# A change to a kernel

A Trainium2 kernel in Tile. Each change is traced through the code before it is run; then its result is given, and at the end why.

## The inputs

From the reference program:

~~~python
D_MODEL = 1024
BATCH = 1
SEQ = 512
DEPTH = 2
CHUNK = 64
Q_BLOCK = 128
PLE_DIM = 256
D_FF = 2816
CONV_DIM = 512
CONV_GROUPS = 8
CONV_K = 3
N_HEADS = 8
NOPE_DIM = 128
ROPE_DIM = 64
V_DIM = 128
Q_LORA = 384
KV_LORA = 256
ROPE_THETA = 10000.0
EPS = 1e-6
QK_DIM = NOPE_DIM + ROPE_DIM
ATTN_SCALE = QK_DIM ** -0.5
IN_SPLITS = (CONV_DIM, CONV_DIM, CONV_DIM, Q_LORA, KV_LORA, ROPE_DIM, D_MODEL, D_MODEL)
IN_COLS = sum(IN_SPLITS)
kernel_name = "hybrid_conv_mla_macaron_ple_trunk"
_drawn_inputs = setup_inputs
def setup_inputs(seed: int = 0) -> dict:
    key = jax.random.key(seed)
    ks = jax.random.split(key, 24)
    f32 = jnp.float32
    def w(k, shape, fan_in):
        return jax.random.normal(k, shape, f32) * (fan_in ** -0.5)
    def gain(k, shape):
        return 1.0 + 0.05 * jax.random.normal(k, shape, f32)
    x = jax.random.normal(ks[0], (BATCH, SEQ, D_MODEL), f32)
    p = jax.random.normal(ks[1], (DEPTH, BATCH, SEQ, PLE_DIM), f32)
    offset = jax.random.randint(ks[2], (BATCH, 1), 0, 4096, dtype=jnp.int32)
    positions = offset + jnp.arange(SEQ, dtype=jnp.int32)[None, :]
    return {
        "x": x,
        "p": p,
        "positions": positions,
        "ffn1_norm": gain(ks[3], (DEPTH, D_MODEL)),
        "ffn1_w_gu": w(ks[4], (DEPTH, D_MODEL, 2 * D_FF), D_MODEL),
        "ffn1_w_down": w(ks[5], (DEPTH, D_FF, D_MODEL), D_FF),
        "mix_norm": gain(ks[6], (DEPTH, D_MODEL)),
        "w_in": w(ks[7], (DEPTH, D_MODEL, IN_COLS), D_MODEL),
        "conv_w": w(ks[8], (DEPTH, CONV_K, CONV_DIM), CONV_K),
        "w_conv_out": w(ks[9], (DEPTH, CONV_DIM, D_MODEL), CONV_DIM),
        "q_norm": gain(ks[10], (DEPTH, Q_LORA)),
        "kv_norm": gain(ks[11], (DEPTH, KV_LORA)),
        "w_uq": w(ks[12], (DEPTH, Q_LORA, N_HEADS * QK_DIM), Q_LORA),
        "w_ukv": w(ks[13], (DEPTH, KV_LORA, N_HEADS * (NOPE_DIM + V_DIM)), KV_LORA),
        "w_mla_out": w(ks[14], (DEPTH, N_HEADS * V_DIM, D_MODEL), N_HEADS * V_DIM),
        "w_o": w(ks[15], (DEPTH, D_MODEL, D_MODEL), D_MODEL),
        "ffn2_norm": gain(ks[16], (DEPTH, D_MODEL)),
        "ffn2_w_gu": w(ks[17], (DEPTH, D_MODEL, 2 * D_FF), D_MODEL),
        "ffn2_w_down": w(ks[18], (DEPTH, D_FF, D_MODEL), D_FF),
        "ple_norm": gain(ks[19], (DEPTH, D_MODEL)),
        "w_ple_gate": w(ks[20], (DEPTH, D_MODEL, D_MODEL), D_MODEL),
        "w_ple_proj": w(ks[21], (DEPTH, PLE_DIM, D_MODEL), PLE_DIM),
        "final_norm": gain(ks[22], (D_MODEL,)),
    }
def setup_inputs(seed=0):
    import zlib
    import numpy as np
    out = dict(_drawn_inputs(seed))
    spreads = {}
    factors = {'q_norm': 8.0, 'kv_norm': 8.0, 'ple_norm': 5.139}
    for name, (base, spread) in spreads.items():
        noise = np.random.default_rng([zlib.crc32(name.encode()), seed]).standard_normal(out[name].shape)
        drawn = base * np.exp(spread * noise) if base else spread * noise
        out[name] = __import__('jax').numpy.asarray(drawn.astype(out[name].dtype))
    for name, factor in factors.items():
        out[name] = (out[name] * factor).astype(out[name].dtype)
    return out
~~~

## The kernel

This version passes the check below. Parts that the changes do not touch are left out, as marked.

~~~python
import math
from contextlib import ExitStack, nullcontext
import concourse.bass as bass
import concourse.tile as tile
from concourse import mybir
from concourse._compat import with_exitstack
from concourse.masks import make_identity
F32 = mybir.dt.float32
F32R = mybir.dt.float32r
I32 = mybir.dt.int32
AF = mybir.ActivationFunctionType
ALU = mybir.AluOpType
AX = mybir.AxisListType
P = 128
# ... lines 15 to 17 left out
ROPE = 64
VD = 128
EPS = 1e-6
# ... lines 21 to 27 stand in the diff
    def __init__(self, nc, src, sp, wp):
        self.nc, self.src, self.sp, self.wp = nc, src, sp, wp
        self.halves = []
        self.tiles = None
        self.ahead = []
    def buffer(self, name):
        return self.sp.tile([P, 1024], F32, tag="st", name=name)
    def raw(self, tiles, step=1024, between=(), first=None):
        i = len(self.halves)
        self.halves.append(tiles)
        st = self.buffer(f"st{i}")
# ... lines 39 to 43 left out
    def load_ahead(self, between, first=None):
        tiles = []
        self.ahead.append((tiles, self.raw(tiles, 512, between, first), 512))
    def split(self, src, step=1024):
        i = self.n_split = getattr(self, "n_split", -1) + 1
        hi = self.wp.tile([P, 1024], F32R, tag="wh", name=f"wh{i}")
        lo = self.wp.tile([P, 1024], F32R, tag="wl", name=f"wl{i}")
        for c in range(0, 1024, step):
            w = slice(c, c + step)
            if i == c == 0:
                self.nc.vector.tensor_copy(hi[:, w], src[:, w])
            else:
                self.nc.scalar.copy(hi[:, w], src[:, w])
            last = self.nc.vector.tensor_tensor(lo[:, w], src[:, w], hi[:, w].bitcast(F32), ALU.subtract)
        self.last_split = last.ins
        return hi, lo
    def close(self):
        self.tiles = None
    def fill(self):
        return 0 if self.tiles is None else len(self.tiles) % 8
# ... lines 64 to 67 left out
    def get(self, *tiles):
        c = self.fill()
        assert self.fits(len(tiles))
        if c == 0:
            if self.ahead:
                self.tiles, st, step = self.ahead.pop(0)
            else:
                self.tiles = []
                st, step = self.raw(self.tiles), 1024
            self.hi, self.lo = self.split(st, step)
        self.tiles += tiles
        w = slice(c * P, (c + len(tiles)) * P)
        return self.hi[:, w], self.lo[:, w]
# ... lines 81 to 86 left out
    def kept(self, tiles, buffer):
        res = []
        st = self.raw(tiles)
        for c in range(0, 1024, 512):
            hi, lo = buffer(f"kh{c}", F32R), buffer(f"kl{c}", F32R)
            self.nc.scalar.copy(hi, st[:, c:c + 512])
            self.nc.vector.tensor_tensor(lo, st[:, c:c + 512], hi.bitcast(F32), ALU.subtract)
            res.append((hi, lo))
        return res
    def wide(self, name, l, k, f):
        return [(name, l, k * P, f * 512 + i * P) for i in range(4)]
# ... lines 98 to 105 stand in the diff
        W = self.W
# ... lines 107 to 128 stand in the diff
    for i, tiles in enumerate(halves):
        for j, (name, l, r, c) in enumerate(tiles):
            a = arrays[name][l]
            cs = (c,) if isinstance(c, int) else c
# ... lines 133 to 137 left out
def trunk_kernel(ctx, tc, dims, x, p, positions, gains, rope_c, final_row, weights, out):
    nc = tc.nc
    S, D, DEPTH, PD, DFF, CONV, QL, KL = dims
    KD = D // P
    NT = S // P
    assert S == 512
    cp = ctx.enter_context(tc.tile_pool(name="cp", bufs=1))
    gp = ctx.enter_context(tc.tile_pool(name="gp", bufs=N_BIG))
    sp = ctx.enter_context(tc.tile_pool(name="sp", bufs=N_RAW))
# ... lines 147 to 162 stand in the diff
            return nc.vector.tensor_tensor(lo, src, hi.bitcast(F32), ALU.subtract)
        else:
            nc.scalar.activation(hi, src, AF.Copy, scale=scale)
            return nc.vector.scalar_tensor_tensor(lo, src, scale, hi.bitcast(F32), ALU.mult, ALU.subtract)
    def mm3(ps, w, v, first, last):
        (wh, wl), (vh, vl) = w, v
        nc.tensor.matmul(ps, wh, vh, start=first, stop=False)
        nc.tensor.matmul(ps, wh, vl, start=False, stop=False)
        nc.tensor.matmul(ps, wl, vh, start=False, stop=last)
    def proj(tiles, vs, name, ps=None):
        ps = PS(name) if ps is None else ps
        o = ps[:, :vs[0][0].shape[1]]
# ... lines 175 to 182 stand in the diff
                for ps, (wh, _) in zip(pss, ws):
                    nc.tensor.matmul(ps, wh, vh, start=True, stop=False)
                for ps, (_, wl) in zip(pss, ws):
                    nc.tensor.matmul(ps, wl, vh, start=False, stop=False)
                for ps, (wh, _) in zip(pss, ws):
                    nc.tensor.matmul(ps, wh, vl, start=False, stop=False)
                continue
            for ps, w in zip(pss, ws):
                mm3(ps, w, (vh, vl), k == 0, k == len(vs) - 1)
        return pss
    ones = cp.tile([P, P], F32R, tag="ones", name="ones")
# ... lines 194 to 204 left out
    for nm, layers, width in (("ffn1", DEPTH, D), ("mix", DEPTH, D), ("ffn2", DEPTH, D), ("ple", DEPTH, D),
                              ("q", DEPTH, QL), ("kv", DEPTH, KL), ("conv", 3 * DEPTH, CONV)):
# ... lines 207 to 210 left out
    def gain(nm, l, k):
        c = col_at[nm, l] + k
        return cols[:, c:c + 1]
    h = [cp.tile([P, S], F32, tag=f"h{k}", name=f"h{k}") for k in range(KD)]
    class Squares:
        def __init__(self, name):
            self.name, self.acc = name, None
        def add(self, t):
            w = t.shape[1]
            if self.acc is None:
                self.acc = G(self.name + "acc")[:, :w]
                nc.scalar.activation(self.acc, t, AF.Square)
                return
            sq = G(self.name + "sq")[:, :w]
            nc.scalar.activation(sq, t, AF.Square)
# ... lines 226 to 234 stand in the diff
        nc.scalar.activation(r, ps, AF.Abs_reciprocal_sqrt, scale=1.0 / n, bias=eps_t)
        nc.scalar.activation(t, r, AF.Square)
        nc.scalar.activation(ms, ps, AF.Identity, scale=1.0 / n, bias=eps_t)
# ... lines 238 to 265 stand in the diff
                    nc.vector.memset(t[j][:, :pt_z[j]].bitcast(F32), 0.0)
            out.append(t)
        return out
    cosT = cp.tile([P, S], F32, tag="cosT", name="cosT")
    sinT = cp.tile([P, S], F32, tag="sinT", name="sinT")
    def rotary():
# ... lines 272 to 287 left out
        for n_, c_ in ((big, c2[0] * 2 ** 15), (big, c2[1] * 2 ** 15), (sml, c2[0]), (big, c2[2] * 2 ** 15), (sml, c2[1]),
                       (big, c2[3] * 2 ** 15), (sml, c2[2]), (big, c2[4] * 2 ** 15), (sml, c2[3])):
# ... lines 290 to 298 left out
        nc.scalar.activation(sinT, ang, AF.Sin, scale=rc[:, 1:2])
    class Halved:
        def __init__(self, nm, l, name):
# ... lines 302 to 307 stand in the diff
        def own(self, j, xs, parts=False):
            H = S // 2
            left, right = slice(0, H), slice(H, S)
            x, t = G(f"{self.name}x{j}"), G(f"{self.name}t{j}")
            nc.scalar.mul(x, h[j], gain(self.nm, self.l, j))
            nc.vector.tensor_tensor(t[:, left], x[:, right], x[:, left], ALU.subtract)
# ... lines 314 to 320 stand in the diff
            H = S // 2
            left, right = slice(0, H), slice(H, S)
            k = j + KD // 2
            x, t, th, tl, parts = self.half.pop(j)
            y, u = G(f"{self.name}y{j}"), G(f"{self.name}u{j}")
            x_ins = nc.scalar.mul(y, h[k], gain(self.nm, self.l, k))
            nc.vector.tensor_tensor(t[:, right], y[:, right], x[:, right], ALU.subtract)
            nc.vector.tensor_tensor(u[:, left], t[:, right], x[:, left], ALU.add)
# ... lines 329 to 383 stand in the diff
        W.close()
        acts = {}
        ys = Halved(nm, l, name)
        n_whole = 4 if first else 0 if early > 2 else 2
        n0 = n_whole // 2
        def finish(n, f, c, src, t):
            i = 2 * n + f
            at = slice(c * H, (c + 1) * H)
            nc.vector.tensor_tensor(t, src, r[:, at].unsqueeze(1).to_broadcast([P, 2, H]), ALU.mult)
            nc.scalar.activation(t[:, 0, :], t[:, 0, :], AF.Silu)
            whole = i in acts
            if not whole:
                acts[i] = G(f"{name}an{i}")
            nc.vector.tensor_tensor(acts[i][:, at], t[:, 1, :], t[:, 0, :], ALU.mult)
# ... lines 398 to 404 stand in the diff
            if n_whole == 0:
                if j < 0:
                    ys.own(k, xs, True)
                elif j < early:
                    ys.other(j, xs)
                if k == KD - 2:
                    for n, j in ((0, 1), (0, 5), (1, 1)):
                        sevens.split(n, j)
# ... lines 413 to 444 stand in the diff
            ps = PS(f"{name}pd{f0}_{m}") if ps is None else ps
            for f in range(f0, f1):
                mm3(ps, W.get((nm + "_w_down", l, f * P, m * P)), acts[f], first_ and f == f0, last and f == f1 - 1)
            if last:
# ... lines 449 to 490 stand in the diff
            for o, i in ((a, a + 32), (a + 32, a)):
                nc.scalar.copy(t2[o:o + 32, :], src[i:i + 32, :])
        nc.vector.tensor_tensor(t1, src, cos, ALU.mult)
# ... lines 494 to 496 left out
    def mixer(l):
        name = f"m{l}"
        W.close()
        xs, acc = normed("mix", l, name)
        o_b, o_c, o_v = 0, CONV, 2 * CONV
        o_q = 3 * CONV
        o_kv = o_q + QL
        o_kr = o_kv + KL
# ... lines 505 to 511 stand in the diff
                t = G(f"{name}{nm}t{k}")
                nc.vector.tensor_tensor(t, ps, r, ALU.mult)
                ts.append(t)
                sq.add(t)
            return ts, sq.parts()
        def lat_norm(ts, acc, nm, scale=1.0):
            rl = rms(acc, len(ts) * P, name + nm, scale)
# ... lines 519 to 525 stand in the diff
            if k % 4 == 0:
                wa, wb = W.halves_of(*kr_cols[k:k + 4])
            t = slice(k % 4 * P, (k % 4 + 1) * P)
            nc.tensor.matmul(pkr, wa[:, t], vh, start=k == 0, stop=False)
# ... lines 530 to 537 left out
        qt = lat_scale(lat_in(o_q, QL, "q"), "q")
        kvt = lat_norm(*kvt, "kv")
        krt = rope(krn, cosT, sinT, name + "kr")
        ys = Halved("mix", l, name)
# ... lines 542 to 567 stand in the diff
            nc.vector.tensor_tensor(t, src, r[:, at].unsqueeze(1).to_broadcast([P, 2, S // 2]), ALU.mult)
            for w in range(2):
                i = 4 * n + 2 * f + w
                if gates[i] is None:
                    gates[i] = G(f"{name}g{i}")
                nc.scalar.activation(gates[i][:, at], t[:, w, :], AF.Sigmoid)
# ... lines 574 to 579 stand in the diff
                self.heads = (2 * pr, 2 * pr + 1)
                self.turned, self.q2, self.kn, self.qn, self.v = None, {}, {}, {}, None
            def q_rope(self):
                ps = proj(W.col("w_uq", l, tuple(hd * (NOPE + ROPE) + NOPE for hd in self.heads), QL), qc, self.n + "qr")
                self.turned = rope(ps, cosT, sinT, self.n + "qr")
# ... lines 585 to 598 left out
            def values(self):
                vs = []
# ... lines 601 to 612 left out
            def keys_queries(self, turned=None):
                last = W.pairs_fit(2, 10)
# ... lines 615 to 621 left out
                    if t == 0 and turned:
                        turned()
# ... lines 624 to 648 stand in the diff
            e = [G(f"{n}e{i}") for i in range(3)]
            e = [e[0][:, :P], e[1][:, :2 * P], e[0][:, P:], e[2]]
            sm = ep.tile([P, 16], F32, tag="sm", name=n + "sm")
            (qh, ql), (kh, kl), q2 = qk.qn[t], qk.kn[t], qk.q2[t]
            for i in range(NT):
                q = slice(i * P, (i + 1) * P)
                n_ = max(2, i + 1) * P
# ... lines 656 to 678 left out
        def mix_v(pr, t, qk):
            n = f"{name}o{pr}{t}"
            ps = PS(n + "av")
            for j in range(NT):
                vh, vl = qk.v[j // 2]
                c = (j % 2) * 256 + t * VD
                o = ps[:, S - pt_h[j].shape[1]:]
# ... lines 686 to 692 stand in the diff
            if k0 == 0:
                mla_ps.append(PS(f"{name}mop{m}"))
# ... lines 695 to 727 left out
        for m in range(KD):
            mla_part(m, N_HEADS - 2 if m < 3 else 0, N_HEADS)
            t = m_b[m]
# ... lines 731 to 736 stand in the diff
    def ple_parts(l, name):
        pt = []
        for k in range(PD // P):
            t = G(f"{name}pi{k}")
            nc.sync.dma_start(out=t, in_=p[l, k * P:(k + 1) * P, :])
            pt.append(split(t, f"{name}p{k}"))
        return pt
# ... lines 744 to 750 stand in the diff
            g = rp.tile([P, S], F32, tag="w", name=f"{name}g{m}")
            nc.vector.tensor_tensor(g, pg, r, ALU.mult)
            nc.scalar.activation(g, g, AF.Sigmoid)
# ... lines 754 to 760 stand in the diff
            if m == 1:
                r = rms(acc, D, name)
                add(0)
            if m >= 1:
                add(m)
    def rms_cols(ss, n, name, bias=None):
        fr = cp.tile([P, 16], F32, tag=name, name=name)
        ms, r, t = (fr[:, 4 * j:4 * j + n] for j in range(3))
        first = nc.scalar.activation(r, ss, AF.Abs_reciprocal_sqrt, scale=1.0 / D, bias=eps_t if bias is None else bias)
        nc.vector.tensor_scalar(ms, ss, 1.0 / D, EPS if bias is None else bias, ALU.mult, ALU.add)
        nc.vector.tensor_tensor(t, r, r, ALU.mult)
        nc.vector.scalar_tensor_tensor(t, t, -0.5, ms, ALU.mult, ALU.mult)
        nc.vector.scalar_tensor_tensor(r, t, 1.5, r, ALU.add, ALU.mult)
# ... lines 774 to 779 stand in the diff
        for f in range(NF):
            nc.sync.dma_start(out=rows[f], in_=final_row[:, f * 512:(f + 1) * 512].to_broadcast([P, 512]))
# ... lines 782 to 788 left out
        def all_tokens(w_name, f, vs, nm, after=None):
            pss = [PS(f"{name}{nm}{f}_{t}") for t in range(NT)]
# ... lines 791 to 813 left out
        sums = cp.tile([P, 4 * NT], F32, tag="sums", name="sums")
        done = {}
        def add(t, f, ps, at=slice(0, 512), part=None):
            g = G(f"{name}g{t}_{f}")[:, at]
            w = at.stop - at.start
            gate = nc.scalar.activation(g, ps[:, :w], AF.Sigmoid, scale=r[:, t:t + 1])
# ... lines 820 to 836 left out
        def scaled_by_act(t, f, rt, dma):
            nc.scalar.activation(hg[t], hg[t], AF.Copy, scale=rt)
# ... lines 839 to 845 stand in the diff
        kept, tiles = [], sum((W.wide("w_ple_gate", l, k, 1) for k in range(KD)), [])
        def between(k):
# ... lines 848 to 856 left out
        pss = all_tokens("w_ple_gate", 0, xs, "pg", between)
        r, _ = rms_cols(between.ss[:, :NT], NT, name + "r")
# ... lines 859 to 867 left out
        for t in range(NT):
            n = 2 if t == NT - 1 else 1
            H = 512 // n
            for i in range(n):
                at = slice(i * H, (i + 1) * H)
# ... lines 873 to 909 left out
def kernel(**inputs):
# ... lines 911 to 915 left out
    S, D = x.shape[1:]
    DEPTH, PD = ins["p"].shape[0], ins["p"].shape[3]
# ... lines 918 to 936 left out
    args = [nc.dram_tensor(n, a.shape, mybir.dt.from_np(a.dtype), kind="ExternalInput").ap()
            for n, a in arrays.items()]
    args.append(nc.dram_tensor("in_weights", (n_halves, P, 8 * P), F32, kind="ExternalInput").ap())
    out = nc.dram_tensor("out_0", (S, D), F32, kind="ExternalOutput").ap()
    with tile.TileContext(nc) as tc:
        halves = trunk_kernel(tc, dims, *args, out)
    assert sum(len(t) for t in halves) == n_tiles and len(halves) <= n_halves
# ... lines 944 to 946 left out
~~~

## The check

Each version is built for the chip and then run in the instruction-level simulator with its race detector on. The run must end, and the outputs must be finite and agree with the reference within bounds. A version can fail by a data race, a semaphore race, a deadlock, NaN or inf, wrong values, a read of memory that it has not written, or a refusal by the build. The simulator fills memory that was never written with NaN and refuses most reads of bytes that still belong to an earlier tile. Tile gives a tile its slot at its first write; tiles of one tag take their slots in the order in which the code first writes them, while other ready work may be reordered; a deadlock over slots is found when the kernel is built. The race detector takes semaphore waits and drains, with what follows from them, as order. Queue order serves between TensorE's matmuls and transposes, except in the row-tile case below; on another engine it does not order a compute instruction's write after an earlier compute instruction's read, whatever the distance. It also counts as data races, when nothing orders them, two engines on one PSUM bank and 32-partition quadrant, reads included; two matmuls from different row tiles of one tiling mode into one bank and quadrant; and two Pool instructions in which different Q7 cores both read or both write the same 16 partitions, the cores being counted from each operand's start partition. A wait on an engine's compute instruction covers its earlier compute instructions. Most reads of SBUF or PSUM bytes last written under another tensor's name are refused, padding included.

## Change 1, to the kernel above

~~~diff
--- before.py
+++ after.py
@@ -21,7 +21,8 @@
 ROPE_THETA = 10000.0
 SCALE = float((NOPE + ROPE) ** -0.5)
 TWO_PI_PARTS = (6.28125, 0.001922607421875, 1.2695789337158203e-05, 3.958120942115784e-09, 1.0231815394945443e-11)
-N_BIG = 60
+N_BIG = 44
+N_PAIR = 8
 N_RAW = 10
 N_WH = 4
 class Stream:
@@ -98,8 +99,8 @@
     def col(self, name, l, c, rows, r0=0):
         return [(name, l, r0 + k * P, c) for k in range(rows // P)]
 class Quad:
-    def __init__(self, W, quarters):
-        self.W = W
+    def __init__(self, W, quarters, early):
+        self.W, self.early = W, early
         for q in ("a11", "a21", "a22", "a12"):
             setattr(self, q, W.raw(quarters[q]))
     def part(self, j):
@@ -107,22 +108,34 @@
         tt = W.nc.vector.tensor_tensor
         if j == 1:
             return W.split(self.a11)
-        if j == 5:
-            self.s = W.buffer("s")
-            tt(self.s, self.a21, self.a22, ALU.add)
-            return W.split(self.s)
         if j == 2:
             return W.split(self.a12)
-        if j == 6:
-            tt(self.s, self.s, self.a11, ALU.subtract)
-            return W.split(self.s)
+        if j == 4:
+            return W.split(self.a22)
         if j == 3:
             tt(self.a12, self.a12, self.s, ALU.subtract)
             return W.split(self.a12)
-        if j == 7:
+        if self.early:
+            if j == 5:
+                self.s = W.buffer("s")
+                tt(self.s, self.a21, self.a22, ALU.add)
+                return W.split(self.s)
+            if j == 6:
+                tt(self.s, self.s, self.a11, ALU.subtract)
+                return W.split(self.s)
             tt(self.a11, self.a11, self.a21, ALU.subtract)
             return W.split(self.a11)
-        return W.split(self.a22)
+        if j == 6:
+            tt(self.a11, self.a11, self.a21, ALU.subtract)
+            self.s = W.buffer("s")
+            tt(self.s, self.a22, self.a11, ALU.subtract)
+            return W.split(self.s)
+        if j == 5:
+            tt(self.a21, self.a21, self.a22, ALU.add)
+            return W.split(self.a21)
+        return W.split(self.a11)
+class HiLo(tuple):
+    pair = None
 def pack(halves, n_halves, arrays):
     import numpy as np
     out = np.zeros((n_halves, P, 8, P), np.float32)
@@ -147,16 +160,48 @@
     wp = ctx.enter_context(tc.tile_pool(name="wp", bufs=N_WH))
     ep = ctx.enter_context(tc.tile_pool(name="ep", bufs=4))
     rp = ctx.enter_context(tc.tile_pool(name="rp", bufs=2))
-    mp = ctx.enter_context(tc.tile_pool(name="mp", bufs=8, space=bass.MemoryType.PSUM))
+    xp = ctx.enter_context(tc.tile_pool(name="xp", bufs=N_PAIR))
     W = Stream(nc, weights, sp, wp)
     def G(name, dt=F32):
         return gp.tile([P, S], dt, tag="g", name=name)
+    class Banks:
+        def __init__(self):
+            self.scope, self.n = None, 0
+        def close(self):
+            if self.scope is not None:
+                self.scope.close()
+            self.scope = ExitStack()
+            self.n += 1
+        def pool(self, name, bufs):
+            return self.scope.enter_context(tc.tile_pool(name=f"{name}{self.n}", bufs=bufs, space=bass.MemoryType.PSUM,
+                                                         reuse_waits="tile"))
+        def eight(self):
+            self.close()
+            self.single = self.pool("mp", 8)
+        def paired(self):
+            self.close()
+            self.chain, self.seeded, self.single = self.pool("bp", 2), self.pool("ap", 1), self.pool("mp", 2)
+    banks = Banks()
+    ctx.callback(lambda: banks.scope.close())
     def PS(name):
-        return mp.tile([P, 512], F32, tag="mm", name=name)
-    def split(src, name, scale=None):
-        hi, lo = G(name + "h", F32R), G(name + "l", F32R)
-        split_to(hi, lo, src, scale)
-        return hi, lo
+        return banks.single.tile([P, 512], F32, tag="mm", name=name)
+    def two(pool, name):
+        return pool.tile([P, 1024], F32, tag="bb", name=name).rearrange("p (w t) -> p w t", t=512)
+    def PB(name):
+        return two(banks.chain, name)
+    def PA(name):
+        return two(banks.seeded, name)
+    def halves(t):
+        return [t[:, 0, :], t[:, 1, :]]
+    def X(name):
+        t = xp.tile([P, 1024], F32R, tag="x", name=name).rearrange("p (a t) -> p a t", t=S)
+        v = HiLo((t[:, 0, :], t[:, 1, :]))
+        v.pair = t
+        return v
+    def split(src, name, scale=None, paired=False):
+        v = X(name) if paired else (G(name + "h", F32R), G(name + "l", F32R))
+        split_to(*v, src, scale)
+        return v
     def split_to(hi, lo, src, scale=None):
         if scale is None:
             nc.scalar.copy(hi, src)
@@ -175,8 +220,7 @@
         for k, (t, v) in enumerate(zip(tiles, vs)):
             mm3(o, W.get(t), v, k == 0, k == len(tiles) - 1)
         return ps
-    def projs(cols_, vs, names, part_by_part=False):
-        pss = [PS(n) for n in names]
+    def projs(cols_, vs, pss, part_by_part=False):
         for k, (vh, vl) in enumerate(vs):
             ws = [W.get(tiles[k]) for tiles in cols_]
             if k == 0 and part_by_part:
@@ -226,9 +270,9 @@
             nc.vector.tensor_tensor(self.acc, self.acc, sq, ALU.add)
         def parts(self):
             return split(self.acc, self.name + "a")
-    def rms(acc, n, name, scale=1.0):
+    def rms(acc, n, name, scale=1.0, ps=None):
         ah, al = acc
-        ps = PS(name + "ps")
+        ps = PS(name + "ps") if ps is None else ps
         nc.tensor.matmul(ps, ones, ah, start=True, stop=False)
         nc.tensor.matmul(ps, ones, al, start=False, stop=True)
         r, t, ms = (rp.tile([P, S], F32, tag=g, name=name + w) for g, w in (("r", "r"), ("w", "t"), ("w", "ms")))
@@ -238,28 +282,32 @@
         nc.vector.scalar_tensor_tensor(t, t, -0.5 * scale, ms, ALU.mult, ALU.mult)
         nc.vector.scalar_tensor_tensor(r, t, 1.5 * scale, r, ALU.add, ALU.mult)
         return r
-    def normed(nm, l, name, after=None):
+    def normed(nm, l, name, after=None, paired=True):
         xs, sq = [], Squares(name)
         for k in range(KD):
-            xs.append(split(h[k], f"{name}x{k}", gain(nm, l, k)))
+            xs.append(split(h[k], f"{name}x{k}", gain(nm, l, k), paired))
             sq.add(h[k])
             if after:
                 after(k, xs)
         return xs, sq.parts()
+    banks.paired()
     x_loads = [dict(out=h[k], in_=x[k * P:(k + 1) * P, :]) for k in range(KD)]
     for k in range(0, KD, 2):
         W.load_ahead(((x_loads[k],), (x_loads[k + 1],)), nc.scalar if k == 0 else None)
     warm = cp.tile([P, 1], F32, tag="warm", name="warm")
     nc.scalar.activation(warm, eps_t, AF.Copy)
-    idle = PS("idle")
-    for i in range(12):
-        nc.tensor.matmul(idle[:, :P], ones.bitcast(F32), ones.bitcast(F32), start=True, stop=True)
+    idle, one = PA("idle"), ones.bitcast(F32)
+    for i in range(8):
+        nc.tensor.matmul(idle[:, 0, :P], one, one, start=True, stop=True)
+    nc.tensor.matmul(idle[:, 1, :].rearrange("p (a t) -> p a t", t=P), one, one.unsqueeze(1).to_broadcast([P, 4, P]),
+                     start=True, stop=True)
     pt_w = [max(2, NT - j) * P for j in range(NT)]
     pt_z = [pt_w[j] - (NT - j) * P for j in range(NT)]
     def turned_tiles(name):
         out = []
+        bufs = [W.buffer(f"{name}pt{i}").bitcast(F32R) for i in range(3)]
         for p_ in "hl":
-            t = [G(f"{name}pt{p_}{i}", F32R) for i in range(3)]
+            t = [b[:, (p_ == "l") * S:][:, :S] for b in bufs]
             t = [t[0], t[1][:, :pt_w[1]], t[2][:, :pt_w[2]], t[2][:, pt_w[2]:]]
             for j in range(NT):
                 if pt_z[j]:
@@ -302,6 +350,9 @@
             self.nm, self.l, self.name = nm, l, name
             self.ys = {p_: [] for p_ in range(1, 8)}
             self.half = {}
+        @staticmethod
+        def both(v, at):
+            return v[0][:, at], v.pair[:, :, at]
         def row(self, j, xs):
             self.own(j, xs)
             self.other(j, xs)
@@ -314,7 +365,7 @@
             th, tl = G(f"{self.name}t{j}h", F32R), G(f"{self.name}t{j}l", F32R)
             if parts:
                 split_to(th[:, left], tl[:, left], t[:, left])
-            self.ys[1].append(tuple(v[:, left] for v in xs[j]))
+            self.ys[1].append(self.both(xs[j], left))
             self.ys[5].append((th[:, left], tl[:, left]))
             self.half[j] = x, t, th, tl, parts
         def other(self, j, xs):
@@ -329,55 +380,105 @@
             nc.vector.tensor_tensor(u[:, right], y[:, left], u[:, left], ALU.subtract)
             at = right if parts else slice(0, S)
             split_to(th[:, at], tl[:, at], t[:, at])
-            uh, ul = G(f"{self.name}u{j}h", F32R), G(f"{self.name}u{j}l", F32R)
-            last = split_to(uh, ul, u)
-            for p_, v, at in ((2, xs[k], left), (3, xs[k], right), (7, (th, tl), right), (6, (uh, ul), left), (4, (uh, ul), right)):
-                self.ys[p_].append(tuple(w[:, at] for w in v))
+            self.ys[7].append((th[:, right], tl[:, right]))
+            for p_, at in ((2, left), (3, right)):
+                self.ys[p_].append(self.both(xs[k], at))
+            for p_, at in ((6, left), (4, right)):
+                v = G(f"{self.name}u{j}_{p_}", F32R).rearrange("p (a t) -> p a t", t=H)
+                last = split_to(v[:, 0, :], v[:, 1, :], u[:, at])
+                self.ys[p_].append((v[:, 0, :], v))
             return x_ins.ins, last.ins
     class Sevens:
         H = S // 2
-        BANK = {1: "b", 6: "b", 7: "b", 4: "b", 5: "c", 3: "c", 2: "a"}
-        def __init__(self, w, l, name, ys, columns, done):
-            self.w, self.l, self.name, self.ys, self.columns, self.done = w, l, name, ys, columns, done
+        def __init__(self, w, l, name, ys, columns, done, early=0):
+            self.w, self.l, self.name, self.ys, self.columns, self.done, self.early = w, l, name, ys, columns, done, early
             self.todo = {}
         def quad(self, n):
-            cs = self.columns(n)
-            quarters = {f"a{a_ + 1}{b_ + 1}": [(self.w, self.l, (4 * b_ + k) * P, c) for k in range(4) for c in cs[a_]]
-                        for a_ in range(2) for b_ in range(2)}
-            return {"w": Quad(W, quarters)}
+            if n not in self.todo:
+                cs = self.columns(n)
+                quarters = {f"a{a_ + 1}{b_ + 1}": [(self.w, self.l, (4 * b_ + k) * P, c) for k in range(4) for c in cs[a_]]
+                            for a_ in range(2) for b_ in range(2)}
+                self.todo[n] = {"w": Quad(W, quarters, n < self.early)}
+            return self.todo[n]
         def split(self, n, j):
-            if n not in self.todo:
-                self.todo[n] = self.quad(n)
-            self.todo[n]["part", j] = self.todo[n]["w"].part(j)
-        def product(self, ps, d, j):
+            d = self.quad(n)
+            d["part", j] = d["w"].part(j)
+        def tile(self, n, what):
+            return G(f"{self.name}{n}{what}").rearrange("p (w t) -> p w t", t=self.H)
+        def joint(self, ps, d, j):
             hi, lo = d.pop(("part", j), None) or d["w"].part(j)
-            for k, (vh, vl) in enumerate(self.ys[j]):
+            for k, (vh, pair) in enumerate(self.ys[j]):
+                for w in range(2):
+                    at = slice((2 * k + w) * P, (2 * k + w + 1) * P)
+                    nc.tensor.matmul(ps[:, w, :].rearrange("p (a t) -> p a t", t=self.H), hi[:, at], pair, start=j == 1 and k == 0,
+                                     stop=False, skip_group_check=True)
+                    nc.tensor.matmul(ps[:, w, :self.H], lo[:, at], vh, start=False, stop=k == 3, skip_group_check=True)
+        def product(self, ps, d, j, start=False):
+            hi, lo = d.pop(("part", j), None) or d["w"].part(j)
+            for k, v in enumerate(self.ys[j]):
+                vh, vl = v if j in (5, 7) else (v[0], v[1][:, 1, :])
                 for w in range(2):
                     at = slice((2 * k + w) * P, (2 * k + w + 1) * P)
                     for i, (a_, b_) in enumerate(((hi, vh), (hi, vl), (lo, vh))):
-                        nc.tensor.matmul(ps[:, w, :], a_[:, at], b_, start=j in (1, 5, 2) and w + k + i == 0,
-                                         stop=w + k + i == 6, skip_group_check=True)
+                        nc.tensor.matmul(ps[:, w, :], a_[:, at], b_, start=start and w + k + i == 0,
+                                         stop=k == 3 and i == 2, skip_group_check=True)
+        def seed(self, n, what):
+            d = self.todo[n]
+            d[what] = PA(f"{self.name}{n}{what}")
+            nc.scalar.copy(d[what].rearrange("p w t -> p (w t)"), d["b"].rearrange("p w t -> p (w t)"))
+        def out(self, n, ps, f, c):
+            t = self.tile(n, f"o{f}{c}")
+            nc.scalar.copy(t, ps[:, :, self.H:])
+            nc.vector.tensor_tensor(t, ps[:, :, :self.H], t, ALU.add)
+            self.done(n, f, c, t, t)
         def step(self, n, j):
-            if n not in self.todo:
-                self.todo[n] = self.quad(n)
-            d = self.todo[n]
-            nn = f"{self.name}{n}"
-            def T(what):
-                return G(nn + what).rearrange("p (w t) -> p w t", t=self.H)
-            bank = self.BANK[j]
-            if j in (1, 5, 2):
-                d[bank] = PS(nn + bank).rearrange("p (w t) -> p w t", t=self.H)
-            ps = d[bank]
-            self.product(ps, d, j)
-            if j in (1, 5, 6):
-                d[j] = T(f"c{j}")
-                nc.scalar.copy(d[j], ps)
-            elif j == 4:
-                self.done(n, 1, 0, ps, T("t"))
+            d, H, early = self.quad(n), self.H, n < self.early
+            tt = nc.vector.tensor_tensor
+            if j == 1:
+                d["b"] = PB(f"{self.name}{n}b")
+                self.joint(d["b"], d, j)
+                if not (early and n):
+                    self.seed(n, "a")
+            elif j == 2:
+                self.joint(d["a"], d, j)
+                self.out(n, d.pop("a"), 0, 0)
+                if n + 1 < self.early:
+                    self.seed(n + 1, "a")
+            elif j == 6:
+                self.joint(d["b"], d, j)
+                if early:
+                    d["u"] = [self.tile(n, f"u{w}") for w in range(2)]
+                    for w in range(2):
+                        nc.scalar.copy(d["u"][w], d["b"][:, :, w * H:(w + 1) * H])
+                    tt(d["c5"], d["c5"], d["u"][1], ALU.add)
+                else:
+                    self.seed(n, "d")
+            elif j == 5:
+                d["c5"] = self.tile(n, "c5")
+                if early:
+                    d["c"] = PS(f"{self.name}{n}c").rearrange("p (w t) -> p w t", t=H)
+                    self.product(d["c"], d, j, True)
+                    nc.scalar.copy(d["c5"], d["c"])
+                else:
+                    self.product(d["d"][:, :, H:], d, j)
+                    nc.scalar.copy(d["c5"], d["d"][:, :, H:])
+            elif j == 7:
+                self.product(d["b"][:, :, :H], d, j)
+                t = d.pop("c5")
+                tt(t, d["b"][:, :, :H], t, ALU.add)
+                self.done(n, 1, 1, t, t)
+            elif j == 3 and early:
+                self.product(d["c"], d, j)
+                t, l = d.pop("u")
+                tt(t, t, l, ALU.add)
+                tt(t, d.pop("c"), t, ALU.add)
+                self.done(n, 0, 1, t, t)
+            elif j == 3:
+                self.joint(d["d"], d, j)
+                self.out(n, d.pop("d"), 0, 1)
             else:
-                i, f, c = {2: (1, 0, 0), 3: (6, 0, 1), 7: (5, 1, 1)}[j]
-                nc.vector.tensor_tensor(d[i], ps, d[i], ALU.add)
-                self.done(n, f, c, d[i], d[i])
+                self.joint(d["b"], d, j)
+                self.out(n, d.pop("b"), 1, 0)
     def ffn(l, nm, name, first=False, beside=None, early=2):
         H = S // 2
         nf = DFF // P
@@ -398,7 +499,7 @@
             if whole:
                 acts[i] = split(acts[i], f"{name}a{i}")
         sevens = Sevens(nm + "_w_gu", l, name, ys.ys, lambda n: [[c + (2 * n + a_) * P for c in (0, DFF)] for a_ in range(2)],
-                        finish)
+                        finish, 0 if n_whole else 2)
         step = sevens.step
         def early_rows(k, xs):
             j = k - KD // 2
@@ -413,32 +514,13 @@
             elif 0 <= j < early:
                 ys.row(j, xs)
         xs, acc = normed(nm, l, name, early_rows)
-        if n_whole == 0:
-            x_ins, sums = ys.other(KD // 2 - 1, xs)
-            with tc.issue_after(x_ins):
-                step(0, 1)
-                step(0, 5)
-            r = rms(acc, D, name)
-            with tc.issue_after(x_ins):
-                step(1, 1)
-                step(1, 5)
-            order = (2, 6, 3)
-        else:
-            cs = [[W.col(nm + "_w_gu", l, c + f * P, D) for c in (0, DFF)] for f in range(n_whole)]
-            names = [[f"{name}p{w}{f}" for w in "gu"] for f in range(n_whole)]
-            n = 2 if first else 1
-            pss = projs(sum(cs[:n], []), xs, sum(names[:n], []), first)
-            r = rms(acc, D, name)
-            for f in range(n, n_whole):
-                pss += projs(cs[f], xs, names[f])
-            for j in range(early, KD // 2):
-                ys.row(j, xs)
-            order = (1, 2, 5, 6, 3)
+        pss, pds = {}, {}
         def activate(f):
             g, u = G(f"{name}gn{f}"), G(f"{name}un{f}")
-            nc.vector.tensor_tensor(g, pss[2 * f], r, ALU.mult)
+            pg, pu = pss.pop(f)
+            nc.vector.tensor_tensor(g, pg, r, ALU.mult)
             nc.scalar.activation(g, g, AF.Silu)
-            nc.vector.tensor_tensor(u, pss[2 * f + 1], r, ALU.mult)
+            nc.vector.tensor_tensor(u, pu, r, ALU.mult)
             nc.vector.tensor_tensor(u, u, g, ALU.mult)
             acts[f] = split(u, f"{name}a{f}")
         def down(m, f0, f1, ps=None, last=True, first_=True):
@@ -449,42 +531,83 @@
                 nc.vector.scalar_tensor_tensor(h[m], ps, 0.5, h[m], ALU.mult, ALU.add)
             return ps
         np_ = nf // 2
-        behind = sums if n_whole == 0 else None
-        for f in range(n_whole - 2):
+        f_last = (np_ - 3) // 2 * 4
+        downs = []
+        def fill():
+            if downs:
+                m, f0 = downs.pop(0)
+                down(m, f0, f0 + 4)
+        def next_quad(n):
+            for i, j in enumerate((1, None, 4, 2, None, 6, None, 5, 7, 3, None)):
+                if j is None:
+                    if i < 10 or downs and downs[0][1] < f_last:
+                        fill()
+                    continue
+                step(n if j == 4 else n + 1, j)
+                if j == 4 and n % 2:
+                    downs.extend((m, 2 * n - 2) for m in range(KD))
+        if n_whole == 0:
+            x_ins, sums = ys.other(KD // 2 - 1, xs)
+            with tc.issue_after(x_ins):
+                step(0, 1)
+                step(0, 5)
+            r = rms(acc, D, name)
+            with tc.issue_after(x_ins):
+                step(1, 1)
+                step(1, 5)
+            behind = sums
+            for n, j in ((0, 2), (0, 6), (0, 3), (0, 7), (1, 2), (0, 4), (1, 6), (1, 3), (1, 7)):
+                with tc.issue_after(behind):
+                    step(n, j)
+                behind = W.last_split
+            n0 = 1
+        else:
+            cs = [[W.col(nm + "_w_gu", l, c + f * P, D) for c in (0, DFF)] for f in range(n_whole)]
+            def whole(f):
+                return halves(PB(f"{name}p{f}"))
+            if first:
+                pss[0], pss[1] = whole(0), whole(1)
+                projs(cs[0] + cs[1], xs, pss[0] + pss[1], True)
+            else:
+                pss[0] = whole(0)
+                projs(cs[0], xs, pss[0])
+            r = rms(acc, D, name, ps=halves(PA(name + "ps"))[0])
+            if first:
+                activate(0)
+                pss[2] = [PS(f"{name}p{w}2") for w in "gu"]
+                projs(cs[2], xs, pss[2])
+                activate(1)
+            for j in range(early, KD // 2):
+                ys.row(j, xs)
+            activate(n_whole - 2)
+            f = n_whole - 1
+            step(n0, 1)
+            pss[f] = [proj(cs[f][0], xs, f"{name}pg{f}")]
+            step(n0, 2)
+            step(n0, 6)
+            pss[f].append(proj(cs[f][1], xs, f"{name}pu{f}"))
+            step(n0, 5)
             activate(f)
-        with tc.issue_after(sums) if n_whole == 0 else nullcontext():
-            for j in order:
-                if n_whole and j in (2, 6):
-                    activate(n_whole - (2 if j == 2 else 1))
-                step(n0, j)
-        for n in range(n0, np_):
-            f0 = (n - 2) // 2 * 4
-            if n == np_ - 1:
-                pds = []
-                for i, j in enumerate((7, 4, None)):
-                    pds.append(down(i, f0, f0 + 4, last=False))
-                    if j:
-                        step(n, j)
-                if beside:
-                    beside()
-                for m in range(KD):
-                    if m < 3:
-                        down(m, f0 + 4, nf, pds[m], first_=False)
-                    else:
-                        down(m, f0, nf)
-                break
-            between = [(lambda m=m, f0=f0: down(m, f0, f0 + 4)) for m in range(4 * (n % 2), 4 * (n % 2) + 4)] if n > 1 else []
-            for i, (n_, j_) in enumerate(((n + 1, 1), (n, 7), (n + 1, 5), (n, 4), (n + 1, 2), (n + 1, 6), (n + 1, 3))):
-                if n_whole == 0 and n < 2:
-                    if (n_, j_) not in ((1, 1), (1, 5)):
-                        with tc.issue_after(behind):
-                            step(n_, j_)
-                        if n == 0 and j_ != 3:
-                            behind = W.last_split
-                else:
-                    step(n_, j_)
-                if i in (1, 2, 3, 5) and between:
-                    between.pop(0)()
+            step(n0, 7)
+            step(n0, 3)
+            if first:
+                downs.extend((m, 0) for m in range(KD))
+        for n in range(n0, np_ - 1):
+            next_quad(n)
+        f0 = f_last
+        left = [m for m in range(KD) if (m, f0) in downs]
+        assert len(left) == len(downs)
+        for m in left[:3]:
+            pds[m] = down(m, f0, f0 + 4, PA(f"{name}pd{m}")[:, 0, :] if len(pds) == 2 else None, last=False)
+            if len(pds) == 1:
+                step(np_ - 1, 4)
+        if beside:
+            beside()
+        for m in range(KD):
+            if m in left[3:]:
+                down(m, f0, nf)
+            else:
+                down(m, f0 + 4, nf, pds.get(m), first_=m not in pds)
     def rope(src, cos, sin, name):
         t1, t2 = G(name + "t1"), G(name + "t2")
         for a in range(0, P, 64):
@@ -505,7 +628,8 @@
         o_gc = o_kr + ROPE
         o_gm = o_gc + D
         def lat_in(c0, width, nm):
-            return [proj(W.col("w_in", l, c0 + k * P, D), xs, f"{name}{nm}p{k}") for k in range(width // P)]
+            pss = halves(PB(f"{name}{nm}p")) + [PS(f"{name}{nm}p2")]
+            return [proj(W.col("w_in", l, c0 + k * P, D), xs, None, pss[k]) for k in range(width // P)]
         def lat_scale(pss, nm):
             ts, sq = [], Squares(name + nm)
             for k, ps in enumerate(pss):
@@ -519,7 +643,8 @@
             for k, t in enumerate(ts):
                 nc.vector.scalar_tensor_tensor(t, t, gain(nm, l, k), rl, ALU.mult, ALU.mult)
             return ts
-        pkv = projs([W.col("w_in", l, o_kv + k * P, D) for k in range(KL // P)], xs, [f"{name}kvp{k}" for k in range(KL // P)])
+        pkv = halves(PB(name + "kvp"))
+        projs([W.col("w_in", l, o_kv + k * P, D) for k in range(KL // P)], xs, pkv)
         pkr = PS(name + "krp")
         kr_cols = W.col("w_in", l, (o_kr, o_kr), D)
         for k, (vh, vl) in enumerate(xs):
@@ -542,26 +667,6 @@
         yc = []
         r2 = G(name + "r2")
         nc.vector.tensor_tensor(r2, r, r, ALU.mult)
-        for k in range(CONV // P):
-            ps = proj(W.col("w_in", l, o_c + k * P, D), xs, f"{name}Cp{k}")
-            c = G(f"{name}c{k}")
-            nc.vector.tensor_tensor(c, ps, r2, ALU.mult)
-            ps = proj(W.col("w_in", l, o_v + k * P, D), xs, f"{name}Vp{k}")
-            z = G(f"{name}z{k}")
-            nc.vector.tensor_tensor(z, ps, c, ALU.mult)
-            y = G(f"{name}y{k}")
-            cw = [gain("conv", l * 3 + j, k) for j in range(3)]
-            nc.scalar.mul(y, z, cw[2])
-            nc.vector.scalar_tensor_tensor(y[:, 1:], z[:, :-1], cw[1], y[:, 1:], ALU.mult, ALU.add)
-            nc.vector.scalar_tensor_tensor(y[:, 2:], z[:, :-2], cw[0], y[:, 2:], ALU.mult, ALU.add)
-            ps = proj(W.col("w_in", l, o_b + k * P, D), xs, f"{name}Bp{k}")
-            b = G(f"{name}b{k}")
-            nc.vector.tensor_tensor(b, ps, r, ALU.mult)
-            nc.vector.tensor_tensor(y, y, b, ALU.mult)
-            yc.append(split(y, f"{name}yc{k}"))
-            ys.row(k, xs)
-            if k == 1:
-                qt = lat_norm(*qt, "q", SCALE)
         gates = [None] * (2 * KD)
         def gate(n, f, c, src, t):
             at = slice(c * (S // 2), (c + 1) * (S // 2))
@@ -574,6 +679,38 @@
         def conv_out(m):
             ps = proj(W.col("w_conv_out", l, m * P, CONV), yc, f"{name}cop{m}")
             nc.vector.tensor_tensor(gates[m], ps, gates[m], ALU.mult)
+        step = Sevens("w_in", l, name + "g", ys.ys,
+                      lambda n: [[o_gc + (4 * n + 2 * a_ + w) * P for w in range(2)] for a_ in range(2)], gate).step
+        for k in range(CONV // P):
+            last = k == CONV // P - 1
+            ps = proj(W.col("w_in", l, o_c + k * P, D), xs, f"{name}Cp{k}")
+            c = G(f"{name}c{k}")
+            nc.vector.tensor_tensor(c, ps, r2, ALU.mult)
+            if last:
+                ys.row(k, xs)
+                step(0, 1)
+            ps = proj(W.col("w_in", l, o_v + k * P, D), xs, f"{name}Vp{k}")
+            z = G(f"{name}z{k}")
+            nc.vector.tensor_tensor(z, ps, c, ALU.mult)
+            y = G(f"{name}y{k}")
+            cw = [gain("conv", l * 3 + j, k) for j in range(3)]
+            nc.scalar.mul(y, z, cw[2])
+            nc.vector.scalar_tensor_tensor(y[:, 1:], z[:, :-1], cw[1], y[:, 1:], ALU.mult, ALU.add)
+            nc.vector.scalar_tensor_tensor(y[:, 2:], z[:, :-2], cw[0], y[:, 2:], ALU.mult, ALU.add)
+            if last:
+                step(0, 2)
+                step(0, 6)
+            ps = proj(W.col("w_in", l, o_b + k * P, D), xs, f"{name}Bp{k}")
+            b = G(f"{name}b{k}")
+            nc.vector.tensor_tensor(b, ps, r, ALU.mult)
+            nc.vector.tensor_tensor(y, y, b, ALU.mult)
+            yc.append(split(y, f"{name}yc{k}"))
+            if not last:
+                ys.row(k, xs)
+            if k == 1:
+                qt = lat_norm(*qt, "q", SCALE)
+        for j in (5, 7, 3):
+            step(0, j)
         class Pair:
             def __init__(self, pr):
                 self.n = f"{name}h{pr}"
@@ -624,25 +761,25 @@
                 if last:
                     self.value_weights()
         pairs = [Pair(pr) for pr in range(N_HEADS // 2)]
-        step = Sevens("w_in", l, name + "g", ys.ys,
-                      lambda n: [[o_gc + (4 * n + 2 * a_ + w) * P for w in range(2)] for a_ in range(2)], gate).step
-        for j in (1, 2, 5, 6, 3):
-            step(0, j)
         n_last = KD // 2 - 1
+        outs = list(range(KD - 1))
+        def conv_outs(n):
+            for m in outs[:n]:
+                conv_out(m)
+            del outs[:n]
         for n in range(n_last):
-            between = [(lambda m=m: conv_out(m)) for m in range(4 * n - 4, min(4 * n, KD - 1))] if n else []
-            order = [(n + 1, 1), (n, 7), (n + 1, 5), (n, 4)]
-            order += [(n + 1, j) for j in ((6, 2, 7, 3, 4) if n + 1 == n_last else (2, 6, 3))]
-            for i, (n_, j_) in enumerate(order):
+            for n_, j_, n_out in ((n + 1, 1, n > 0), (n, 4, 0), (n + 1, 2, 0), (n + 1, 6, 1), (n + 1, 5, 0), (n + 1, 7, 0),
+                                  (n + 1, 3, 1)):
                 step(n_, j_)
-                if i in (1, 2, 3, 4 if n + 1 == n_last else 5) and between:
-                    between.pop(0)()
-                if (n_, j_) == (n_last, 7):
-                    qc = [split(t, f"{name}qn{k}") for k, t in enumerate(qt)]
+                conv_outs(n_out)
+                if (n_, j_) == (n_last, 6):
+                    qc = [split(t, f"{name}qn{k}", paired=True) for k, t in enumerate(qt)]
                     kvc = [split(t, f"{name}kvn{k}") for k, t in enumerate(kvt)]
-                    krh, krl = split(krt, name + "kr")
-                if (n_, j_) == (n_last, 3):
-                    pairs[0].q_rope()
+                    krh, krl = split(krt, name + "kr", paired=True)
+        conv_outs(len(outs))
+        pairs[0].q_rope()
+        step(n_last, 4)
+        banks.eight()
         m_a, m_b = gates[:KD], gates[KD:]
         def scores(pr, t, qk):
             n = f"{name}s{pr}{t}"
@@ -686,7 +823,7 @@
                 nc.tensor.matmul(o, vh[:, c:c + VD], pt_h[j], start=j == 0, stop=False)
                 nc.tensor.matmul(o, vh[:, c:c + VD], pt_l[j], start=False, stop=False)
                 nc.tensor.matmul(o, vl[:, c:c + VD], pt_h[j], start=False, stop=j == NT - 1)
-            return split(ps, n + "o")
+            return split(ps, n + "o", paired=True)
         mla_cols = [W.col("w_mla_out", l, m * P, N_HEADS * VD) for m in range(KD)]
         mla_ps = []
         def mla_part(m, k0, k1):
@@ -731,6 +868,7 @@
             nc.vector.tensor_tensor(t, mla_ps[m], t, ALU.mult)
             nc.vector.tensor_tensor(t, t, m_a[m], ALU.add)
             merged.append(split(t, f"{name}mg{m}"))
+        banks.paired()
         for m in range(KD):
             ps = proj(W.col("w_o", l, m * P, D), merged, f"{name}wop{m}")
             nc.vector.tensor_tensor(h[m], ps, h[m], ALU.add)
@@ -744,7 +882,7 @@
     def ple(l):
         name = f"e{l}"
         pt = ple_parts(l, name)
-        xs, acc = normed("ple", l, name)
+        xs, acc = normed("ple", l, name, paired=False)
         pss = []
         def add(m):
             pg, pp = pss[m]
@@ -754,7 +892,7 @@
             nc.vector.tensor_tensor(g, pp, g, ALU.mult)
             nc.vector.tensor_tensor(h[m], h[m], g, ALU.add)
         for m in range(KD):
-            pg, pp = PS(f"{name}gp{m}"), PS(f"{name}pp{m}")
+            pg, pp = halves((PA if m % 3 == 2 else PB)(f"{name}gp{m}"))
             proj(W.col("w_ple_gate", l, m * P, D), xs, None, pg)
             proj(W.col("w_ple_proj", l, m * P, PD), pt, None, pp)
             pss.append((pg, pp))
@@ -774,6 +912,7 @@
         return r, first.ins
     def ple_last(l):
         name = f"e{l}"
+        banks.eight()
         pt = ple_parts(l, name)
         NF = D // 512
         rows = [G(f"fg{f}") for f in range(NF)]
@@ -839,7 +978,7 @@
             store(t, f, hg[t], dma)
         xs, sq = [], Squares(name)
         for k in range(KD):
-            xs.append(split(h[k], f"{name}x{k}", gain("ple", l, k)))
+            xs.append(split(h[k], f"{name}x{k}", gain("ple", l, k), True))
         ins = [inputs(0)]
         for k in range(KD):
             sq.add(h[k])
~~~

### Trace

1. Hunks in order.
- Constants: N_BIG 60 to 44, new N_PAIR 8.
- Quad: takes `early`; the late form builds S3 in a11, S2 in s and S1 in a21. New tuple class HiLo.
- Pools: new SBUF pool xp. PSUM becomes either "eight" (mp 8) or "paired" (bp 2x2, ap 1x2, mp 2 banks). X gives a joined hi/lo tile.
- projs takes its PSUM tiles; rms takes an optional one; normed is paired by default.
- Idle matmuls go to PA; turned_tiles uses three "st" buffers.
- Halved stores (hi, pair) operands; u is split into two joined tiles.
- Sevens is rewritten with joint, product, seed, out and step. ffn gets a new order and a queue of downs.
- Mixer: lat_in and pkv in PB; gate steps moved into the conv loop; qc, kr and the head outputs paired; pool switches.
- ple uses PA/PB; ple_last uses eight banks.

2. Space. gp drops 16 x 2048 = 32768 bytes and xp adds 8 x 4096 = 32768, so the SBUF total is unchanged. Paired PSUM is 4 + 2 + 2 = 8 banks; eight is 8. `banks.close()` closes the old scope before opening the next, and the callback, registered after the SBUF pools, runs before they close.

3. Product algebra, late quads. Operands: ys[1]=B11, ys[5]=B12-B11, ys[7]=B22-B12, ys[6]=T2, ys[4]=B21-T2, ys[2]=B21, ys[3]=B22. Step 1 gives b=P1 and a=P1. Step 2 gives a=P1+P2, summed over both halves: C11. Step 6 gives b=P1+P6 and d the same. Step 5 adds P5 in d's second half and copies it: c5 = U2lo+P5. Step 7 adds P7 in b's first half, and t = U2hi+P7+U2lo+P5 = C22. Step 3 adds P3 to d: C12. Step 4 adds A22(B21-T2) to b; its halves sum to C21. All four agree.

4. Weights, late: step 6 makes a11=a11-a21 and s=a22-a11(new)=S2. Step 5 then makes a21+a22. Step 7 splits a11. Step 3 uses a12-s after step 2 split a12. Is a11 spoiled before step 1 splits it? Every order has 1 before 6, and 6 before 5 and 7. Closed.

5. Early quads: c5=P5, then `tt(d["c5"], d["c5"], d["u"][1], ALU.add)` makes P5+U2lo; step 7 is as above. c=P5+P3 plus u0+u1 gives C12. The order (0,2),(0,6),(0,3),(0,7),(1,2),(0,4),(1,6),(1,3),(1,7) has 1 and 5 first. Quad 1's seed waits for (0,2), when b holds only P1 of quad 1. The single "a" tile is free by then.

6. joint: the pair slice is [P,2,256] and the output [P,512] viewed as [P,2,256], one bank per w. `start=j == 1 and k == 0` clears each bank once; the lo product adds to the first half, whose bits are set. product with start: both w share one bank of c, and only w+k+i==0 starts; w=1 finds clear bits and overwrites. Legal.

7. Seeding. Does a matmul with start=False add onto the ScalarE copy? The Trainium skill's PSUM page says engine writes leave has_written alone, so a nonzero seed needs bits already set on all 512 columns of both PA banks. Idle sets only columns 0..127 of the first (`idle[:, 0, :P]`, start=True) and all 512 of the second. Before the first seed, `rms(..., ps=halves(PA(name + "ps"))[0])` writes the full first bank. The first FFN therefore has both banks set. Seeded products never start, and pds in PA is a 512-wide write. The mixer inherits set bits.

8. After banks.eight(), banks 4 and 5 hold whatever matmul came last. Score tiles may be 256 wide after a start, which would leave bits clear. A later seed in paired mode then depends on the last users being wide. mix_v's first matmul has pt_h[0], 512 wide, with start. The mla tiles are output projections of all 512 tokens, eight of them, with mop3 to mop7 opened after the last mix_v. Three mla tiles opened before the others plus five late ones and the av tiles can cover all eight slots. The slot choice and the lines between are left out, so this is a residual risk, with no fault visible. In the two-whole FFN, rms also rewrites the first bank; ple at m=2 and 5 writes both PA banks fully.

9. PSUM slots. Late: b(n) and b(n+1) fill bp. `a` ends at 2, `d` at 3, before the next 1. Early: c0, rms's tile and c1 use mp's two slots; c1 waits only on rms. ple: m=0 and 1 in PB, rms in PS, add(0) and add(1), then PA for m=2. No cycle.

10. Downs, first FFN: n0=2, queue 8 of f0=0. n=2 fills 4, leaving 4. n=3: one, then eight more, then three: 8 left. The pattern repeats; at n=9, 3 remain after the first fill, eight of f0=16 join, two go, and the i=10 condition (12<16) pops the last f0=12, leaving eight. The assert holds. Other FFNs: n0=1; n=1 adds (m,0) and fills three: 5, then 1 after n=2. n=9: 1 goes, eight are added, two go: left is 2..7. m=0,1 take down(m,20,22) with first_=True; m=2,3,4 continue pds; 5,6,7 run 16..22. Every f is covered once.

11. There pds[2] and pds[3] hold both PS slots while m=0 asks for one. Cycle? pds[2]'s remaining matmuls need no new slot; their weights are two tiles each in an adjacent chunk, with four wh slots. Other ready work may overtake, so the slot comes free.

12. xp. At (n_last,6) x0..x3 were last read by (n_last,1), while x4..x7 serve step 3. qc (3) plus kr (1) need exactly four slots. Head outputs then take x4..x7 and the slots of qc and kr as those finish. The last one follows the last scores, so 7 outputs plus kr fit 8. When qc ends against the fifth output is in left-out lines; the qc reads do not depend on that output.

13. G tiles in the mixer near (3,2): gates 12, yc 8, t 8, u 8, latents 6 = 42, out tile 43, two gates 45, one over 44. Is it a deadlock? Step (3,6) needs no G tile: it writes b and seeds d after a's reads, which precede the gates. It frees the four `u..6` tiles. Closed by `self.joint(d["b"], d, j)` reading ys[6].

14. conv_outs: conv_out(2) runs after (0,4) gave gates[2] its first half; conv_out(6) after (1,4). `outs[:n]` with a bool is legal. ys.row(3) precedes step(0,1). Every vector add takes at most one PSUM input. Scalar and vector reads of one bank in `out` are chained through t.

15. turned_tiles: three "st" buffers stay held during attention, leaving seven for the stream. Columns 0..511 are hi and 512..1023 lo, disjoint; the zero pads are still memset before use.

16. Weighing: no certain fault. Algebra, counts and slots close. The riskiest access is the first start=False matmul on a seeded PA bank, closed for the first FFN by the full-width rms matmul and the 512-wide idle matmul. Leftover bits after the eight-bank phase (wrong values), then a slot cycle, are the remaining possibilities. The forecast is a pass.

Verdict before the run: it passes the check (chance of passing: 75 in 100).

### Result

The version passed the check.

## Why change 1 passed

A near version deadlocked:

~~~text
DeadlockException: Deadlock detected!
Tile m0g15_4921 (needed by I-4922, InstActivation from kernel.py::673) is waiting for a slot of tag 'g' of pool 'gp' (bufs=36); all of that tag's slots are held by m0g0_4039, m0g10_4639, m0g11_4641, m0g12_4785, m0g13_4787, m0g14_4919, m0g1_4041, m0g2_4167, m0g3_4169, m0g3c5_4858, m0g4_4279, m0g5_4281, m0g6_4389, m0g7_4391, m0g8_4535, m0g9_4537, m0krh_4854, m0krl_4855, m0kvn0h_4846, m0kvn0l_4847, m0kvn1h_4850, m0kvn1l_4851, m0qn0h_4834, m0qn0l_4835, m0qn1h_4838, m0qn1l_4839, m0qn2h_4842, m0qn2l_4843, m0yc0h_3612, m0yc0l_3613, m0yc1h_3737, m0yc1l_3738, m0yc2h_3876, m0yc2l_3877, m0yc3h_4102, m0yc [cut]
[cut]
~~~

From that version to this one (the hunks that bear on the fault; 2 others are left out):

~~~diff
--- before.py
+++ after.py
@@ -22,6 +22,6 @@
 SCALE = float((NOPE + ROPE) ** -0.5)
 TWO_PI_PARTS = (6.28125, 0.001922607421875, 1.2695789337158203e-05, 3.958120942115784e-09, 1.0231815394945443e-11)
-N_BIG = 36
-N_PAIR = 12
+N_BIG = 44
+N_PAIR = 8
 N_RAW = 10
 N_WH = 4
@@ -378,9 +381,11 @@
             at = right if parts else slice(0, S)
             split_to(th[:, at], tl[:, at], t[:, at])
-            us = X(f"{self.name}us{j}")
-            last = split_to(*us, u)
             self.ys[7].append((th[:, right], tl[:, right]))
-            for p_, v, at in ((2, xs[k], left), (3, xs[k], right), (6, us, left), (4, us, right)):
-                self.ys[p_].append(self.both(v, at))
+            for p_, at in ((2, left), (3, right)):
+                self.ys[p_].append(self.both(xs[k], at))
+            for p_, at in ((6, left), (4, right)):
+                v = G(f"{self.name}u{j}_{p_}", F32R).rearrange("p (a t) -> p a t", t=H)
+                last = split_to(v[:, 0, :], v[:, 1, :], u[:, at])
+                self.ys[p_].append((v[:, 0, :], v))
             return x_ins.ins, last.ins
     class Sevens:
@@ -769,7 +774,7 @@
                 conv_outs(n_out)
                 if (n_, j_) == (n_last, 6):
-                    qc = [split(t, f"{name}qn{k}") for k, t in enumerate(qt)]
+                    qc = [split(t, f"{name}qn{k}", paired=True) for k, t in enumerate(qt)]
                     kvc = [split(t, f"{name}kvn{k}") for k, t in enumerate(kvt)]
-                    krh, krl = split(krt, name + "kr")
+                    krh, krl = split(krt, name + "kr", paired=True)
         conv_outs(len(outs))
         pairs[0].q_rope()
~~~

The tightest place is the last gate quad of the mixer, where gates, latents and conv outputs share tag `g`. The near version stopped there, at `m0g15`, with all 36 slots taken: 15 gates, `m0g3c5`, 12 split tiles (six `qn`, four `kvn`, two `kr`) and eight `yc` (the list is cut at the last). The next gate is a 37th.

None can go first. `m0g3c5` is still to be read for gate 15. The `yc` tiles serve a conv_out for m = 7, since `outs = list(range(KD - 1))` leaves it for later. The splits serve `q_rope` and the pairs, which also come later than this step.

Here `qc = [split(t, f"{name}qn{k}", paired=True) ...]` and the paired `kr` take those eight tiles out of `g`, and `N_BIG = 44` adds eight slots. The four `u{j}_4` tiles move into `g`, so the same place needs 15 + 1 + 4 + 8 + 4 = 32, and 33 with gate 15. If the eight `t` tiles are still live it is 41.

The earlier crowding at (3,2) reaches 45 wanted, but `step(n_last, 6)` needs no `g` slot and frees four `u{j}_6` tiles.

The trace in hindsight. The forecast was right. Step 13 decided it: 12 + 8 + 8 + 8 + 6 = 42, then 43 and 45 recount correctly, and (3,6) does free four tiles. It stopped there and never counted the later gate at (3,7), where the near version died; that count is 33 of 44. Step 11 leaned on the scheduler letting other matmuls overtake, and steps 8 and 12 leaned partly on left-out lines. The pass settles the slot doubts of steps 9, 11, 12 and 13 for this build, and in the simulator the leftover written-bits doubt of step 8. On a chip that doubt is not run.

To carry over. When a change moves tiles between two pools and resizes both, count the live tiles of each tag at every later first write up to the last one of the phase, including tiles kept for a later consumer, and not only at the first crowded point.
